# A change to a kernel

A Trainium2 kernel in raw Bass. Each change is traced through the code before it is run; then its result is given, and at the end why.

## The inputs

From the reference program:

~~~python
D_MODEL = 1024
BATCH = 1
SEQ = 256
DEPTH = 1
HEAD_DIM = 64
DIL_GROUPS = ((128, 1), (512, 4), (2048, 16))
A_HEADS_PER_GROUP = 4
A_HEADS = A_HEADS_PER_GROUP * len(DIL_GROUPS)
A_OUT = A_HEADS_PER_GROUP * HEAD_DIM
B_HEADS = 4
B_V_DIM = 2 * HEAD_DIM
B_OUT = B_HEADS * B_V_DIM
C_HEADS = 4
C_OUT = C_HEADS * HEAD_DIM
IDX_HEADS = 8
IDX_DIM = 64
TOPK_MAX = 256
D_FF = 2816
NUM_BUCKETS = 32
MAX_DISTANCE = 2048
BIAS_HEADS = A_HEADS + B_HEADS + C_HEADS
Q_BLOCK = 128
RMS_EPS = 1e-6
A_QKV_COLS = 3 * A_HEADS * HEAD_DIM
B_QK_COLS = 4 * B_HEADS * HEAD_DIM
B_V_COLS = B_HEADS * B_V_DIM
C_COLS = C_HEADS * HEAD_DIM + 2 * HEAD_DIM
IDX_COLS = IDX_HEADS * IDX_DIM + IDX_DIM + IDX_HEADS
GATE_COLS = 3 * D_MODEL
N_IN = A_QKV_COLS + B_QK_COLS + B_V_COLS + C_COLS + IDX_COLS + GATE_COLS
CTX_LEN = 256
GRID_W = 64
HY_WIDTH = 512
HY_BANDS = 16
HY_EMB = 2 * HY_BANDS + 1
HY_FILTER_ORDER = 64
HY_DECAY_TARGET = 1e-2
HY_DECAY_SHORT = 0.3
HY_DECAY_LONG = 1.5
def setup_inputs(seed=0):
    out = dict(first_inputs(seed))
    for name, value in second_inputs(seed + 1).items():
        if name != "x":
            out[name + "_2"] = value
    return out
def setup_inputs(seed=0):
    import zlib
    import numpy as np
    out = dict(_drawn_inputs(seed))
    spreads = {}
    factors = {'diff_lambda': 3.464,
     'hy_conv_b_2': 3.187,
     'hy_ffn_b1_2': 4.201,
     'hy_ffn_b2_2': 2.736,
     'hy_freq_2': 7.518,
     'rw_ln_b_2': 7.163}
    for name, (base, spread) in spreads.items():
        noise = np.random.default_rng([zlib.crc32(name.encode()), seed]).standard_normal(out[name].shape)
        drawn = base * np.exp(spread * noise) if base else spread * noise
        out[name] = jnp.asarray(drawn.astype(out[name].dtype))
    for name, factor in factors.items():
        out[name] = (out[name] * factor).astype(out[name].dtype)
    return out
~~~

## The kernel

This version passes the check below. Parts that the changes do not touch are left out, as marked.

~~~python
import math
from contextlib import ExitStack
import concourse.bass as bass
import numpy as np
from concourse import mybir
P = 128
T = 256
TT = T // P
D = 1024
KC = D // P
D_FF = 2816
FC = D_FF // P
# ... lines 13 to 24 left out
HYC, RWC = HY_COLS // P, RW_COLS // P
# ... lines 26 to 129 left out
def with_splits(split, tiles, after):
    for k, i in enumerate(tiles):
        split(i)
        if k >= 2:
            after(k - 2)
    for k in range(max(0, len(tiles) - 2), len(tiles)):
        after(k)
def product3(nc, out, lhs, rhs, start, stop, shared=False):
# ... lines 138 to 143 stand in the diff
        for t in range(TT):
            nc.scalar.activation(xn[:, t], src[:, t], ACT.Square, accum_out=ss[:, t:t + 1]).then_inc(S["squares"], 1)
        eng.wait_ge(S["mean"], 1)
        nc.scalar.activation(ss[:, 4:6], ss[:, 2:4], ACT.Sqrt).then_inc(S["root"], 1)
    def dve(eng, ch):
        eng.wait_ge(S["squares"], TT)
        nc.vector.tensor_scalar(ss[:, 2:4], ss[:, 0:2], 1.0 / D, EPS, ALU.mult, ALU.add).then_inc(S["mean"], 1)
# ... lines 151 to 166 left out
    def pe(eng):
        for q in range(4):
# ... lines 169 to 173 left out
            for k in range(4):
                kk = 4 * half + k
                mm = nc.tensor.transpose(ps[:, q % 2, k * P:k * P + P], xn[:, t, kk * P:kk * P + P], g.ident[:])
# ... lines 177 to 179 left out
class Normed:
    def __init__(self, nc, g, S, src, xn, j):
        self.nc, self.g, self.S, self.src, self.xn, self.j = nc, g, S, src, xn, j
# ... lines 183 to 200 left out
    def pe(self, pe, q):
        t, half = q // 2, q % 2
        for k in range(4):
            kk = 4 * half + k
            mm = self.nc.tensor.transpose(self.g.ps[:, q, k * P:k * P + P], self.xn[:, t, kk * P:kk * P + P], self.g.ident[:])
        mm.then_inc(self.S["n_turned"], 1)
    def place(self, part, q):
        t, half = q // 2, q % 2
        return self.g.xt2[part][:, 4 * half:4 * half + 4, P * t:P * t + P]
# ... lines 210 to 226 left out
class Entry:
    order = [(0, 0), (1, 0), (0, 1), (1, 1)]
    def __init__(self, nc, g, S, src, gain, pair, first):
        self.nc, self.g, self.S, self.src, self.gain, self.pair, self.first = nc, g, S, src, gain, pair, first
    def quarter(self, q, k):
        t, half = self.order[q]
        kk = 4 * half + k
        return (self.g.ps[:, 4 + q, k * P:k * P + P], self.gain[:, kk:kk + 1],
                self.pair[0][:, kk, P * t:P * t + P], self.pair[1][:, kk, P * t:P * t + P])
    def pe(self, pe):
        for q, (t, half) in enumerate(self.order):
            for k in range(4):
# ... lines 239 to 244 stand in the diff
        nc, g, S = self.nc, self.g, self.S
        split_hi(nc, g, act, self.first)
        for q in range(4):
            act.wait_ge(S["turned"], q + 1)
            for k in range(4):
                ps, gain, hi, lo = self.quarter(q, k)
                ins = nc.scalar.activation(hi, ps, ACT.Copy, scale=gain)
# ... lines 252 to 258 left out
        nc, g, S = self.nc, self.g, self.S
# ... lines 260 to 271 left out
def setup_phase(nc, g, I):
    with ExitStack() as ctx:
        S = Sems(nc, ctx, "setup")
# ... lines 275 to 310 left out
        def _(sp):
            sp.dma_start(g.ident[:], I["k_ident"]).then_inc(S["ident"], 16)
# ... lines 313 to 321 left out
        def _(pe):
            pe.wait_ge(S["ident"], 16)
            pe.wait_ge(S["rows"], n_rows)
            nc.tensor.transpose(g.ps[:, 0, 0:NA], rows[0:NA, 0, :], g.ident[0:NA, 0:NA])
            for h in range(2):
                nc.tensor.transpose(g.ps[:, 3, 12 * h:12 * h + 12], paired(wide[:])[:, 0, h], g.ident[0:12, 0:12])
            nc.tensor.transpose(g.ps[:, 1, 0:NB], rows[0:NB, 1, :], g.ident[0:NB, 0:NB]).then_inc(S["cols"], 1)
# ... lines 329 to 350 left out
def ffn_phase(nc, g, name, gain_row, beside=None):
    with ExitStack() as ctx:
        S = Sems(nc, ctx, name)
        side = beside(S, ctx, name) if beside else None
# ... lines 355 to 359 left out
        xt, ps = g.xt2, g.ps
# ... lines 361 to 375 left out
        def _(sp):
            if side:
                side.start_loads(sp)
                for k in range(2 * pairs):
                    load_tiles(g, sp, first + k + R + 1)
                    side.load(sp, k)
                side.load_context(sp)
            load_tiles(g, sp, down0 + pairs + R)
            if side:
                side.store(sp)
        @block.tensor
        def _(pe):
            entry.pe(pe)
            for k in range(2 * pairs):
                m, u = k // 2, k % 2
                if side:
                    side.pe(pe, k)
                w = split_pair(g, pe, first + k, KC)
                bank = ps[:, 2 * (m % 2) + u, :]
                if m >= 2 and u == 0:
                    pe.wait_ge(S["hid"], m - 1)
                if k == 0:
                    for c in range(KC):
                        if c % 4 == 0:
                            entry.pe_half(pe, c // 4)
                        for f in range(2):
                            mm = product3(nc, bank[:, T * f:T * f + T], [x[:, c, P * f:P * f + P] for x in w],
# ... lines 403 to 405 left out
                for f in range(2):
# ... lines 407 to 411 left out
                    for c in range(KC):
                        mm = product3(nc, bank[:, T * f:T * f + T], [x[:, c, P * f:P * f + P] for x in w],
                                      [x[:, c, :] for x in xt], c == 0, c == KC - 1)
                mm.then_inc(g.split_used, 1)
            for m in range(pairs):
                w = split_pair(g, pe, down0 + m, 2)
                if m == 0:
                    pe.wait_ge(S["rstd_copied"], 1)
                    if side:
                        side.pe_read(pe)
                pe.wait_ge(S["hid"], m + 1)
                if side:
                    side.pe_down(pe, m, S["hid"], pairs)
                for c in range(2):
                    f = 2 * m + c
                    for t in range(TT):
                        for n in range(2):
# ... lines 429 to 434 stand in the diff
            if side:
                side.act_start(act)
            def gate(k):
                if side:
                    side.act(act, k) if k < 2 * pairs else side.act_down(act, k - 2 * pairs)
                if k >= 2 * pairs or k % 2:
                    return
# ... lines 442 to 445 left out
            if side:
                side.act_end(act)
        @block.gpsimd
        def _(pool):
            if side:
                side.pool_start(pool)
            pool.wait_ge(S["rstd_copied"], 1)
            for m in range(pairs):
                if side and m == 5:
                    side.pool(pool)
                pool.wait_ge(S["silu"], m + 1)
                nc.gpsimd.tensor_tensor(both(silu[:, m % 2]), both(silu[:, m % 2]), per_token(rstd), ALU.mult).then_inc(S["weighed"], 1)
            if side:
                side.normed.pool(pool)
        @block.vector
        def _(dve):
# ... lines 462 to 464 left out
            for t in range(TT):
                nc.vector.tensor_scalar(diag[:, t], g.ident[:], g.ss[:, 6 + t:7 + t], None, ALU.mult).then_inc(S["diag"], 1)
# ... lines 467 to 469 left out
            def evacuate(k):
                if k >= 2 * pairs:
                    if side:
                        side.dve_down(dve, ch, k - 2 * pairs)
                    return
                m = k // 2
                if side:
                    side.dve(dve, ch, k)
# ... lines 478 to 494 left out
class Gates:
    def __init__(self, nc, g, S, pr, parts, i0, n):
        self.nc, self.g, self.S, self.pr, self.parts, self.i0, self.n = nc, g, S, pr, parts, i0, n
    def sem_of(self, own, of_tiles, q):
        m, r = q // 4, q % 4
        return (of_tiles, self.i0 + m + 1) if r == 3 else (self.S[own], 3 * m + r + 1)
    def weights(self, q):
        i = self.i0 + q // 4
        n = 2 * (self.g.stream.src[i][0] // KC)
        return self.g.ring[:, i % R, n * (q % 4):n * (q % 4) + n], [x[:, q % 2, 0:n] for x in self.parts]
    def hi(self, act, q):
        ring, (hi, lo) = self.weights(q)
        if q % 4 == 0:
            wait_tile(self.g, act, self.i0 + q // 4)
# ... lines 509 to 516 left out
    def pe(self, pe, q):
# ... lines 518 to 522 left out
        for k in range(2):
            c = 2 * (q % 4) + k
            for t in range(TT):
                mm = product3(self.nc, self.g.ps[:, 7, 256 * t:256 * t + n], [x[:, c, P * t:P * t + P] for x in self.g.xt2],
                              [x[:, k] for x in parts], c == 0 and t == 0, c == KC - 1, shared=True)
        mm.then_inc(self.sem_of("gate_used", self.g.split_used, q)[0], 1)
    def copy_out(self, act, m):
        i = self.i0 + m
        wait_used(self.g, act, i)
        n = self.g.stream.src[i][0] // KC
        c0 = N_IN - 256 * (self.n - m) + (256 - self.g.stream.src[self.i0 + self.n - 1][0] // KC)
# ... lines 534 to 543 left out
def mixer_phase(nc, g):
    with ExitStack() as ctx:
        S = Sems(nc, ctx, "mix")
# ... lines 547 to 549 left out
        ps = g.ps
# ... lines 551 to 553 left out
        with ExitStack() as inner:
            S1 = Sems(nc, inner, "mixin")
            split_buffers(nc, inner, g, "mixin")
            entry = Entry(nc, g, S1, g.x, g.va[:, ROW_A["mix_norm"]:ROW_A["mix_norm"] + KC], g.xt2, in0)
# ... lines 558 to 591 left out
def mixer_attention(nc, g, pr, gate0, n_gates):
    with ExitStack() as ctx:
        S = Sems(nc, ctx, "att")
        def sb(name, shape):
            return ctx.enter_context(nc.sbuf_tensor(name, shape, F32))
        ps = g.ps
# ... lines 598 to 601 left out
        with ExitStack() as inner:
# ... lines 603 to 696 left out
            def _(pe):
# ... lines 698 to 703 left out
                for q, i in enumerate(order):
# ... lines 705 to 714 left out
                    for t in range(TT):
                        src = twice[:, t, int(c0 > C_COL + 256), :] if single else pr[:, t, c0:c0 + P]
                        mm = nc.tensor.transpose(ps[:, q % 4, P * t:P * t + P], src, g.ident[:])
# ... lines 718 to 734 left out
def index_scores(nc, g, pr, qt, score, gates):
    with ExitStack() as ctx:
        S = Sems(nc, ctx, "idx")
# ... lines 738 to 741 left out
        ps = g.ps
# ... lines 743 to 745 left out
        def _(sp):
            load_tiles(g, sp, gates.i0 + 3 + R)
# ... lines 748 to 816 left out
def softmax_units(nc, g, pr, qt, score, keep, gates):
    with ExitStack() as ctx:
        S = Sems(nc, ctx, "sm")
# ... lines 820 to 825 left out
        ps, o = g.ps, g.o
# ... lines 827 to 853 left out
        def _(sp):
            load_tiles(g, sp, gates.i0 + gates.n + R)
# ... lines 856 to 860 left out
        def _(pe):
# ... lines 862 to 875 left out
            def turn(i):
# ... lines 877 to 880 left out
                for j in range(n_turn[u]):
                    for kt in range(t + 1):
                        n = (t + 1) * j + kt
                        mm = nc.tensor.transpose(ps[:, 4 + n // 4, P * (n % 4):P * (n % 4) + P],
                                                 lg[:, i % 2, j, P * kt:P * kt + P], g.ident[:])
                mm.then_inc(S["turned"], 1)
            def outputs(i):
# ... lines 888 to 891 left out
                for j in range(n_turn[u]):
                    for kt in range(t + 1):
# ... lines 894 to 899 left out
                        last = n == 3 * (t + 1) - 1 if joint else kt == t
                        mm = nc.tensor.matmul(ps[:, 6, c:c + w], pt[:, i % 2, n, :], v, start=first, stop=last)
                mm.then_inc(S["o_ps"], 1)
            scores(0)
            for i in range(len(steps)):
                if i % 2 == 0 and i + 2 < len(steps):
                    scores(i // 2 + 1)
                turn(i)
# ... lines 908 to 1034 left out
def column_product(nc, g, pe, i, bank, entry=None):
    w = split_pair(g, pe, i, KC)
    n = w[0].shape[2]
    if entry:
        for c in range(KC):
            if c % 4 == 0:
                entry.pe_half(pe, c // 4)
            for t in range(TT):
                mm = product3(nc, bank[:, 256 * t:256 * t + n], [x[:, c, P * t:P * t + P] for x in g.xt2],
# ... lines 1044 to 1046 left out
    for t in range(TT):
        for c in range(KC):
            mm = product3(nc, bank[:, 256 * t:256 * t + n], [x[:, c, P * t:P * t + P] for x in g.xt2],
                          [x[:, c, :] for x in w], c == 0, c == KC - 1)
    mm.then_inc(g.split_used, 1)
def turn_rows(nc, g, pe, S, src, dst_name, n, bank0=0):
    q = 0
    for t in range(TT):
        for half in range(n // 4):
            if q >= 2:
                pe.wait_ge(S[dst_name], q - 1)
            for k in range(4):
                kk = 4 * half + k
                mm = nc.tensor.transpose(g.ps[:, bank0 + q % 2, P * k:P * k + P], src[:, t, P * kk:P * kk + P], g.ident[:])
# ... lines 1061 to 1066 left out
def turned_hi(nc, g, act, S, pair, dst_name, n, bank0=0):
# ... lines 1068 to 1070 left out
def turned_lo(nc, g, dve, S, pair, dst_name, n, bank0=0):
# ... lines 1072 to 1076 left out
def mixer_out(nc, g, pr):
    with ExitStack() as ctx:
        S = Sems(nc, ctx, "mo")
        def sb(name, shape):
            return ctx.enter_context(nc.sbuf_tensor(name, shape, F32))
        ps, o = g.ps, g.o
# ... lines 1083 to 1090 left out
        def turned_o(part, q):
            x = g.xt2[part][:, :, P * (q % 2):P * (q % 2) + P]
# ... lines 1093 to 1095 left out
        def turned_y(part, q):
            return (g.xt2[part][:, 4 * (q % 2):4 * (q % 2) + 4, P * (q // 2):P * (q // 2) + P],
# ... lines 1098 to 1100 left out
        def summed(bank, t):
            return ps[:, bank + 2 * t:bank + 2 * t + 2, :].rearrange("p b n -> p (b n)")
# ... lines 1103 to 1150 left out
        def _(dve):
# ... lines 1152 to 1161 left out
            def gate(branch, t, dst, bank):
# ... lines 1163 to 1167 left out
                return v.tensor_tensor(dst, summed(bank, t), gate_of(branch, t), ALU.mult)
# ... lines 1169 to 1215 left out
        def _(pe):
            def turn(src, t, chunks, bank, turned):
                for n, k in enumerate(chunks):
                    mm = nc.tensor.transpose(ps[:, bank, P * n:P * n + P], src[:, t, P * k:P * k + P], g.ident[:])
                mm.then_inc(S[turned], 1)
            def part(i, t, k0, bank, first, last):
                w = split_pair(g, pe, i, 2)
                for n_chunk in range(2):
                    for n in range(2):
                        mm = product3(nc, ps[:, bank + 2 * t + n, :], [x[:, k0 + n_chunk, P * t:P * t + P] for x in g.xt2],
                                      [x[:, n_chunk, 512 * n:512 * n + 512] for x in w], first and n_chunk == 0, last and n_chunk == 1)
                return mm
            for t in range(TT):
                turn(o, t, (0, 1, 6, 7), t, "ot_turned")
# ... lines 1230 to 1233 left out
            for t in range(TT):
                turn(o, t, range(2, 6), 2 + t, "ot_turned")
# ... lines 1236 to 1244 left out
            for half in range(2):
                turn(y, 0, range(4 * half, 4 * half + 4), half, "yt_turned")
# ... lines 1247 to 1250 left out
            for half in range(2):
                turn(y, 1, range(4 * half, 4 * half + 4), 2 + half, "yt_turned")
# ... lines 1253 to 1261 left out
def token_product(nc, g, pe, lhs, i0, n_tiles, k0=0):
    for m in range(n_tiles):
        w = split_pair(g, pe, i0 + m, 2)
# ... lines 1265 to 1271 left out
def tile_product(nc, g, pe, lhs, i, t, k, first, last):
    w = split_pair(g, pe, i, 2)
    for c in range(2):
        for n in range(2):
            mm = product3(nc, g.ps[:, 4 + 2 * t + n, :], [x[:, k + c, P * t:P * t + P] for x in lhs],
                          [x[:, c, 512 * n:512 * n + 512] for x in w], first and c == 0, last and c == 1)
    return mm
def allocate(nc, ctx, g):
    def sb(name, shape):
        return ctx.enter_context(nc.sbuf_tensor(name, shape, F32))
    g.ps = ctx.enter_context(nc.psum_tensor("ps", [P, 8, 512], F32))
    g.bias_stored = ctx.enter_context(nc.semaphore("bias_stored"))
    g.ring = sb("ring", [P, R, WT])
    g.ident, g.va, g.vb = sb("ident", [P, P]), sb("va", [P, NA]), sb("vb", [P, NB])
# ... lines 1286 to 1290 left out
    g.xt2 = [ctx.enter_context(nc.sbuf_tensor(f"xt_{part}", [P, KC, T], F32R)) for part in ("hi", "lo")]
# ... lines 1292 to 1309 left out
def first_block(nc, g, I, ctx, dump=None):
# ... lines 1311 to 1324 left out
def constants():
    ident = np.eye(P, dtype=np.float32)
# ... lines 1327 to 1343 left out
    return {"k_ident": ident, "k_flip": np.ascontiguousarray(ident[::-1]), "k_onehot": onehot, "k_dmask": dmask.astype(np.float32), "k_causal": causal.astype(np.float32)}
CH = 32
NCH = T // CH
PAIRS = 4
# ... lines 1348 to 1351 left out
TPE = 3 * KC
ER = 16
EXPERTS_PER_TURN = 2
# ... lines 1355 to 1369 left out
class Modulation:
# ... lines 1371 to 1375 left out
        self.nc, self.g, self.I, self.S, self.ps = nc, g, I, S, g.ps
# ... lines 1377 to 1398 left out
        I, S = self.I, self.S
# ... lines 1400 to 1419 left out
    def load_sums(self, sp):
        S = self.S
        for i in range(2):
            sp.wait_ge(S[f"mod_stored{i}"], 16 * self.n_tiles)
        sp.wait_ge(S["spectrum"], 5)
# ... lines 1425 to 1437 left out
        S = self.S
# ... lines 1439 to 1441 left out
    def pe(self, pe, k):
        S, ps, mm_, fz = self.S, self.ps, self.nc.tensor.matmul, self.fz
# ... lines 1444 to 1481 left out
        if self.SPEC <= k < self.SPEC + 4:
            j = k - self.SPEC
            pe.wait_ge(S["spectrum"], j + 1)
            for t in range(TT):
                side = self.fsum if j < 2 else self.fdiff
                mm = mm_(ps[:, 7, :], fz[:, t, P * j:P * j + P], side[:, t], start=t == 0, stop=t == TT - 1)
            mm.then_inc(S["spec_ps"], 1)
    def pe_read(self, pe):
        pe.wait_ge(self.S["mod_rows"], self.n_tiles)
        pe.wait_ge(self.S["spectrum"], 5)
# ... lines 1492 to 1498 left out
    def pe_down(self, pe, m, hid, n_hid):
        if m == 2:
            pe.wait_ge(hid, n_hid)
            pe.wait_ge(self.S["mod_back"], 48)
            for h in range(2):
                for j in range(4):
                    self.nc.tensor.matmul(self.ps[:, 0, 96 + 8 * h:104 + 8 * h], paired(self.pair_sums[:, j])[:, 0, h],
                                          self.g.ident[0:8, 0:8], start=j == 0, stop=j == 3)
            for j in range(4):
                mm = self.nc.tensor.matmul(self.ps[:, 0, 0:96], self.sums[:, j, :], self.g.ident[0:96, 0:96], start=j == 0, stop=j == 3)
# ... lines 1509 to 1536 left out
    def pe_post(self, pe):
        pe.wait_ge(self.S["n_scaled"], 4)
        pe.wait_ge(self.S["post"], 2)
        self.nc.tensor.transpose(self.ps[0:2 * KC, 3, 0:P], self.post[:].rearrange("p j k -> p (j k)"), self.g.ident[:]
# ... lines 1541 to 1545 left out
        S, nc, g = self.S, self.nc, self.g
# ... lines 1547 to 1549 left out
    def act(self, act, k):
        S, nc = self.S, self.nc
# ... lines 1552 to 1560 left out
        if self.TAPS <= k < self.TAPS + 4:
# ... lines 1562 to 1564 left out
            nc.scalar.activation(self.decay[:, t, HY_W * n:HY_W * n + HY_W], self.side(j), ACT.Abs).then_inc(S["abs"], 1)
    def side(self, j):
# ... lines 1567 to 1571 left out
        S, tt = self.S, self.nc.gpsimd.tensor_tensor
# ... lines 1573 to 1580 left out
    def dve(self, dve, ch, k):
        S, g, ps, v, arg, k2 = self.S, self.g, self.ps, self.nc.vector, self.arg, self.k2
# ... lines 1583 to 1595 left out
        if self.TAPS <= k < self.TAPS + 4:
# ... lines 1597 to 1601 left out
            v.tensor_tensor(self.side(j), ps[:, 7, :], self.decay[:, t, HY_W * n:HY_W * n + HY_W], ALU.mult).then_inc(S["tap"], 1)
# ... lines 1603 to 1605 left out
        if k == self.LAST:
            dve.wait_ge(S["last_ps"], 1)
            dve.wait_ge(S["inorm"], 1)
            v.tensor_tensor(g.ny[0:1], ps[0:1, 7, :], self.inorm[0:1, :], ALU.mult).then_inc(S["spectrum"], 1)
        if self.SPEC <= k < self.SPEC + 4:
            j = k - self.SPEC
            dve.wait_ge(S["spec_ps"], j + 1)
            v.tensor_tensor(g.hs[:, j], ps[:, 7, :], self.inorm[:], ALU.mult).then_inc(S["spectrum"], 1)
        if k == 15:
            dve.wait_ge(S["sides"], 1)
    def dve_end(self, dve, ch):
        S, g, v = self.S, self.g, self.nc.vector
# ... lines 1618 to 1627 left out
        dve.wait_ge(S["mod_read"], 1)
        for j, (m, name) in enumerate(((2, "norm1_post_2"), (5, "norm2_post_2"))):
            v.tensor_tensor(self.post[:, j], m3[:, KC * m:KC * m + KC, 0], col(g, name, 0, KC), ALU.mult).then_inc(S["post"], 1)
        for j, (m, r, norm) in enumerate(((1, 0, "norm1_pre_2"), (1, 1, "norm1_pre_2"))):
            ch.add(v.scalar_tensor_tensor(g.scale[:, j, :], m3[:, KC * m:KC * m + KC, r], 1.0, col(g, norm, 0, KC), ALU.add, ALU.mult))
        for j, (m, r) in enumerate(((0, 0), (0, 1))):
            ch.add(v.tensor_copy(g.shift[:, j, :], m3[:, KC * m:KC * m + KC, r]))
# ... lines 1635 to 1641 stand in the diff
            w = split_pair(g, pe, i, KC)
        if n >= banks:
            pe.wait_ge(S["fcopied"], n - banks + 1)
        for k in range(KC):
            mm = product3(nc, g.ps[:, n % banks, 0:T], [y[:, k, s:s + P] for y in w], [y[:, k, :] for y in x],
                          k == 0, k == KC - 1)
        if n % 2 or n == n_chunks - 1:
            mm.then_inc(g.split_used, 1)
        else:
            mm.then_inc(S["even_chunk"], 1)
        if n in after:
            after[n](pe)
def wait_feature(g, eng, S, i0, n, last):
    if n % 2 or n == last:
        wait_used(g, eng, i0 + n // 2)
# ... lines 1657 to 1669 left out
class UnitKeys:
    def __init__(self, nc, g, I, S, sb, keys, banks, squares=None):
        self.nc, self.g, self.I, self.S, self.keys, self.banks = nc, g, I, S, keys, banks
        self.squares, self.norm = squares or sb("key_squares", [P, PAIRS, T]), sb("key_norm", [RW_HEADS, 2, T])
        self.sum, self.back = sb("head_sum", [P, PAIRS * RW_HEADS]), sb("head_back", [RW_HEADS, RW_WIDTH])
    def load(self, sp):
        sp.dma_start(self.sum[:], self.I["k_headsum"]).then_inc(self.S["key_consts"], 16)
        sp.dma_start(self.back[:], self.I["k_headback"]).then_inc(self.S["key_consts"], 16)
# ... lines 1678 to 1684 left out
    def pe_sums(self, pe):
        pe.wait_ge(self.S["key_consts"], 32)
        pe.wait_ge(self.S["key_squares"], 1)
        for c in range(PAIRS):
            mm = self.nc.tensor.matmul(self.g.ps[0:RW_HEADS, self.banks[0], 0:T], self.sum[:, RW_HEADS * c:RW_HEADS * c + RW_HEADS],
                                       self.squares[:, c], start=c == 0, stop=c == PAIRS - 1)
        mm.then_inc(self.S["key_sums"], 1)
    def dve_sums(self, dve):
        dve.wait_ge(self.S["key_sums"], 1)
        self.nc.vector.tensor_scalar(self.norm[:, 0], self.g.ps[0:RW_HEADS, self.banks[0], 0:T], 1e-24, None, ALU.max
# ... lines 1695 to 1701 left out
    def pe_back(self, pe):
        pe.wait_ge(self.S["key_inverse"], 1)
        for c in range(PAIRS):
            mm = self.nc.tensor.matmul(self.g.ps[:, self.banks[1] + c // 2, T * (c % 2):T * (c % 2) + T], self.back[:, P * c:P * c + P],
                                       self.norm[:, 0], start=True, stop=True)
        mm.then_inc(self.S["key_back"], 1)
    def dve_units(self, dve):
# ... lines 1709 to 1711 left out
        return self.nc.vector.scalar_tensor_tensor(kk, kk, -1.0, self.g.ps[:, self.banks[1]:self.banks[1] + 2, :].rearrange("p b n -> p (b n)"),
                                                   ALU.mult, ALU.mult)
def context_phase(nc, g, I, z):
    with ExitStack() as ctx:
        S = Sems(nc, ctx, "ctx")
# ... lines 1717 to 1720 left out
        units = UnitKeys(nc, g, I, S, sb, z[:, 4:8], (5, 6))
        split_buffers(nc, ctx, g, "ctx")
        i0 = g.stream.first["w_state"]
        tiles = range(i0, i0 + 5)
        block = ctx.enter_context(nc.Block(no_gpsimd_drain=True))
        @block.sync
        def _(sp):
            units.load(sp)
            load_tiles(g, sp, i0 + 5)
            load_lora(g, sp, I, 0)
# ... lines 1731 to 1737 stand in the diff
            pool.wait_ge(S["keys_mixed"], PAIRS)
            units.pool(pool)
        @block.scalar
        def _(act):
            for dst, name in ((g.masks[:].rearrange("p d n -> p (d n)"), "k_masks"), (g.blkmask[:], "k_blkmask"), (g.pat[:], "k_pat"),
                              (g.blk16[:].rearrange("p d n -> p (d n)"), "k_blk16"), (g.restart[:], "k_restart"), (g.ident2[:], "k_ident2")):
                act.dma_start(dst, I[name]).then_inc(S["consts"], 16)
            def copy_out(k):
                for n in range(2 * k, min(2 * k + 2, 9)):
                    wait_feature(g, act, S, i0, n, 8)
# ... lines 1748 to 1752 left out
                if k == 2:
                    act.wait_ge(S["keys_mixed"], PAIRS)
                    units.act_squares(act)
                if k == 3:
                    units.act_root(act)
# ... lines 1758 to 1763 left out
        def _(dve):
            ch = Chain(dve, S["dve"])
            def mix(k):
# ... lines 1767 to 1779 left out
                if k == 3:
                    units.dve_sums(dve)
                    units.dve_inverse(dve)
                if k == 4:
                    units.dve_units(dve)
            with_splits(lambda i: split_lo(nc, g, dve, i), tiles, mix)
            dve.wait_ge(S["normed"], TT)
def project_phase(nc, g, I, z, zh, yh):
    with ExitStack() as ctx:
        S = Sems(nc, ctx, "proj2")
# ... lines 1790 to 1794 left out
        units = UnitKeys(nc, g, I, S, sb, z[:, 4:8], (3, 6), zt[:].rearrange("p t n -> p (t n)").rearrange("p (c n) -> p c n", c=PAIRS))
        split_buffers(nc, ctx, g, "proj")
        ps, hs = g.ps, g.hs
        i0 = g.stream.first["w_in_2"]
        nf, banks = HYC + RWC, 3
        tiles = range(i0, i0 + nf // 2)
# ... lines 1801 to 1803 left out
        def _(sp):
# ... lines 1805 to 1807 left out
            units.load(sp)
            load_lora(g, sp, I, 0)
            load_tiles(g, sp, i0 + nf // 2 + R)
        @block.tensor
        def _(pe):
            mm_ = nc.tensor.matmul
            def turn(pe):
                pe.wait_ge(S["z"], 1)
                for t in range(TT):
                    for c in range(4):
                        mm = nc.tensor.transpose(ps[:, 4 + t, P * c:P * c + P], zh[:, 4 + c, P * t:P * t + P], g.ident[:])
                mm.then_inc(S["zturn"], 1)
            def spectrum(pe):
# ... lines 1821 to 1830 left out
            def key_sums(pe):
                pe.wait_ge(S["ny"], 1)
                units.pe_sums(pe)
            def back(pe, h):
                pe.wait_ge(S["ys"], h + 1)
                for c in (2 * h, 2 * h + 1):
                    out = ps[:, 4 + h, T * (c % 2):T * (c % 2) + T]
                    for k in range(4):
                        mm_(out, ys[:, k, P * c:P * c + P], gi[:, k, :], start=k == 0, stop=False)
                    mm = mm_(out, ny[0:1, P * c:P * c + P], alt[0:1, :], start=False, stop=True)
                mm.then_inc(S["conv"], 1)
            def last(pe):
# ... lines 1843 to 1849 stand in the diff
            nc.gpsimd.tensor_tensor(zh[:, 4:8], zh[:, 4:8], zh[:, 8:12], ALU.mult).then_inc(S["z"], 1)
            pool.wait_ge(S["mixed"], 16)
            units.pool(pool)
        @block.scalar
        def _(act):
            def copy_out(k):
                for n in (2 * k, 2 * k + 1):
                    wait_feature(g, act, S, i0, n, nf - 1)
                    if n >= 4:
                        act.wait_ge(S["mixed"], n - 3)
                    nc.scalar.copy(raw[:, n % 4, :], ps[:, n % banks, 0:T]).then_inc(S["fcopied"], 1)
# ... lines 1861 to 1864 left out
                if k == 8:
                    act.wait_ge(S["mixed"], 16)
                    act.wait_ge(S["zspec"], 1)
                    units.act_squares(act)
                if k == 10:
                    units.act_root(act)
# ... lines 1871 to 1874 left out
        def _(dve):
# ... lines 1876 to 1905 left out
            def after(k):
                mix(2 * k)
                if k == 12:
                    ch(units.dve_units(dve))
# ... lines 1910 to 1917 left out
                if k == 9:
                    units.dve_sums(dve)
                if k == 10:
                    units.dve_inverse(dve)
# ... lines 1922 to 1924 left out
            with_splits(lambda i: split_lo(nc, g, dve, i), tiles, after)
# ... lines 1926 to 1940 left out
def recurrence_inputs(nc, g, I, z, ar, bk, tok, pc, store, part, st, ctx_only, name, d):
    with ExitStack() as ctx:
        S = Sems(nc, ctx, name + "i")
# ... lines 1944 to 1949 left out
        ps, kk = g.ps, g.kk
        turn0 = 2 if d else 6
        before = States(nc, g, S, store, part, st, ctx_only, 0) if d else None
# ... lines 1953 to 1960 left out
        first, last = (CH - 1, 0) if d else (0, CH - 1)
# ... lines 1962 to 1968 left out
        def _(pe):
# ... lines 1970 to 1972 left out
                                 z[0:64, 12, :], start=True, stop=True).then_inc(S["lora_w"], 1)
                mm = nc.tensor.matmul(ps[:, 4 + c // 2, T * (c % 2):T * (c % 2) + T], g.lora[64:P, P * c:P * c + P],
                                      z[64:P, 12, :], start=True, stop=True)
            mm.then_inc(S["lora"], 1)
            if d:
                for n in range(NCH):
                    before.pe_step(pe, n)
# ... lines 1980 to 1985 stand in the diff
                        pe.wait_ge(S["tokcopy"], q - 1)
                    for c in range(PAIRS):
                        src = (v_[:, c], ar[:, c, 0], ebk[:, 0, c], ebk[:, 1, c])[j][:, P * t:P * t + P]
                        mm = nc.tensor.transpose(ps[:, turn0 + q % 2, P * c:P * c + P], src, g.ident[:])
                    mm.then_inc(S["tokturn"], 1)
                    q += 1
        @block.scalar
        def _(act):
# ... lines 1994 to 2005 left out
            nc.scalar.activation(pc[:], chunked(cum[:])[:, :, :, last], ACT.Exp, scale=DECAY).then_inc(S["exp"], 1)
# ... lines 2007 to 2079 left out
def recurrence_chunks(nc, g, ar, bk, tok, pc, store, part, ctx_only, name, d):
    with ExitStack() as ctx:
        def sb(nm, shape):
            return ctx.enter_context(nc.sbuf_tensor(f"{name}c_{nm}", shape, F32))
        S = Sems(nc, ctx, name + "c")
        ps, v = g.ps, nc.vector
# ... lines 2086 to 2114 left out
        def bank(h4, r):
# ... lines 2116 to 2118 left out
        def spread_places(s, r):
            first, k0, n = {1: (0, 0, 8), 2: (P, 0, 8), 3: (P, 1, 4), 4: (0, 0, 4)}[r]
            return (ps[:, bank(s, r), first:first + CH * n].rearrange("p (m j) -> p m j", j=CH),
# ... lines 2122 to 2128 left out
        def _(pe):
            mm_ = nc.tensor.matmul
            for (t, h4), r, n in order():
                s, out = h4, ps[:, bank(h4, r), :]
# ... lines 2133 to 2160 left out
                elif r == 2:
# ... lines 2162 to 2166 left out
                    for c in range(4):
                        mm_(out[group(c), P:2 * P], eye, g.ident[:], start=False, stop=True)
                    for c in range(4):
                        mm = mm_(out[group(c), 2 * P:3 * P], b2[:, c], spread[:, s, 0, c], start=True, stop=True)
                elif r == 3:
# ... lines 2172 to 2176 left out
                    for hs in range(4):
                        mm = mm_(out[group(hs), P:2 * P], eye, g.ident[:], start=False, stop=True)
# ... lines 2179 to 2212 left out
        def slots(h4, r):
            return ps[:, bank(h4, r), 0:4 * wide].rearrange("p (h n) -> p h n", h=4)
# ... lines 2215 to 2290 left out
        def _(dve):
# ... lines 2292 to 2294 left out
            for (t, h4), r, n in order():
# ... lines 2296 to 2300 left out
                flat = ps[:, bank(h4, r), :]
# ... lines 2302 to 2352 left out
        self.nc, self.g, self.S, self.store, self.part, self.st, self.ctx_only, self.d = nc, g, S, store, part, st, ctx_only, d
# ... lines 2354 to 2357 left out
        nc, S, st, ps, part = self.nc, self.S, self.st, self.g.ps, self.part
# ... lines 2359 to 2403 left out
                else:
                    self.nc.vector.tensor_copy(dst, src)
def recurrence_states(nc, g, store, part, st, ctx_only, name, d):
    with ExitStack() as ctx:
        S = Sems(nc, ctx, name + "s")
        states = States(nc, g, S, store, part, st, ctx_only, d)
        normed = Normed(nc, g, S, g.x, g.xn, 0) if ctx_only else None
# ... lines 2411 to 2416 stand in the diff
                    normed.pe(pe, n)
        if normed:
            @block.scalar
            def _(act):
                for q in range(4):
                    normed.act_hi(act, q)
        @block.vector
# ... lines 2424 to 2433 left out
def merge_phase(nc, g, I, z, yh, store):
    with ExitStack() as ctx:
        S = Sems(nc, ctx, "mg")
# ... lines 2437 to 2448 left out
        ps, v = g.ps, nc.vector
        i0, hy0, rw0, out0 = (g.stream.first[n] for n in ("w_gates", "hy_proj", "rw_proj", "w_out_2"))
# ... lines 2451 to 2453 left out
        def branch_rows(part, t):
            return (g.xt2[part][:, PAIRS:2 * PAIRS, P * t:P * t + P], ps[:, 1 + t, :].rearrange("p (c n) -> p c n", c=PAIRS))
# ... lines 2456 to 2465 left out
        def turned_mixed(part, q):
            return (g.xt2[part][:, 4 * (q % 2):4 * (q % 2) + 4, P * (q // 2):P * (q // 2) + P],
# ... lines 2468 to 2470 left out
        def wait_sum(eng, t, last, n):
            if t:
                wait_used(g, eng, last)
            else:
                eng.wait_ge(S["first_tile"], n)
        @block.tensor
        def _(pe):
            mm_ = nc.tensor.matmul
            def turn(t):
                for half in range(2):
                    for k in range(4):
# ... lines 2482 to 2487 stand in the diff
                column_product(nc, g, pe, i0 + i, ps[:, i % 2, :])
            pe.wait_ge(S["consts"], 80)
            pe.wait_ge(S["slg"], 1)
            pe.wait_ge(S["q"], 1)
            pe.wait_ge(S["gates"], 8)
            for t in range(TT):
                mm_(ps[:, 2 + t, :], slg[:, P * t:P * t + P], gup[:], start=True, stop=True)
                for c in range(PAIRS):
                    mm = mm_(ps[:, 0, 8 * t + 2 * c:8 * t + 2 * c + 2], q[:, c, P * t:P * t + P], hsel[:], start=True, stop=True)
            mm.then_inc(S["rwgate"], 1)
            pe.wait_ge(S["yh"], 1)
            token_product(nc, g, pe, g.xt2, hy0, 2)
            pe.wait_ge(S["yrw"], 1)
            for t in range(TT):
# ... lines 2502 to 2507 stand in the diff
                mm = tile_product(nc, g, pe, g.xt2, rw0, t, PAIRS, True, False)
                if t:
                    mm.then_inc(g.split_used, 1)
                    pe.wait_ge(S["mixed"], 1)
                    turn(0)
                mm = tile_product(nc, g, pe, g.xt2, rw0 + 1, t, PAIRS + 2, False, True)
                mm.then_inc(g.split_used, 1) if t else mm.then_inc(S["first_tile"], 1)
            pe.wait_ge(S["mt"], 1)
            tile_product(nc, g, pe, g.xt2, out0, 0, 0, True, False)
            pe.wait_ge(S["mixed"], 2)
            turn(1)
            tile_product(nc, g, pe, g.xt2, out0 + 1, 0, 2, False, False)
            pe.wait_ge(S["mt"], 3)
            tile_product(nc, g, pe, g.xt2, out0, 1, 0, True, False).then_inc(g.split_used, 1)
            tile_product(nc, g, pe, g.xt2, out0 + 1, 1, 2, False, False).then_inc(g.split_used, 1)
            pe.wait_ge(S["mt"], 4)
            tile_product(nc, g, pe, g.xt2, out0 + 2, 0, 4, False, False)
            tile_product(nc, g, pe, g.xt2, out0 + 3, 0, 6, False, True).then_inc(S["first_tile"], 1)
            tile_product(nc, g, pe, g.xt2, out0 + 2, 1, 4, False, False).then_inc(g.split_used, 1)
            tile_product(nc, g, pe, g.xt2, out0 + 3, 1, 6, False, True).then_inc(g.split_used, 1)
        @block.scalar
        def _(act):
            def gate(i):
                wait_used(g, act, i0 + i)
                nc.scalar.activation(gates[:, :, 256 * i:256 * i + 256],
                                     ps[:, i % 2, :].rearrange("p (t n) -> p t n", t=TT), ACT.Sigmoid).then_inc(S["gates"], 1)
            for k in range(10):
                split_hi(nc, g, act, i0 + k)
# ... lines 2536 to 2542 left out
            nc.scalar.copy(g.xt2[0][:, 0:4], yh[:]).then_inc(S["yh_hi"], 1)
# ... lines 2544 to 2566 left out
        def _(dve):
            ch = Chain(dve, S["dve"])
            for i in range(3):
                split_lo(nc, g, dve, i0 + i)
# ... lines 2571 to 2581 left out
            for i in (3, 4):
                split_lo(nc, g, dve, i0 + i)
# ... lines 2584 to 2591 left out
            for i in range(5, 10):
                split_lo(nc, g, dve, i0 + i)
            dve.wait_ge(S["yh_hi"], 1)
            v.tensor_tensor(g.xt2[1][:, 0:4], yh[:], g.xt2[0][:, 0:4].bitcast(F32), ALU.subtract).then_inc(S["yh"], 1)
# ... lines 2596 to 2660 left out
def router_phase(nc, g, I, xet, mt, aff):
    with ExitStack() as ctx:
        S = Sems(nc, ctx, "rt")
# ... lines 2664 to 2672 left out
        ps, v = g.ps, nc.vector
        gain, shift = g.scale[:, 2, :], g.shift[:, 2, :]
        block = ctx.enter_context(nc.Block(no_gpsimd_drain=True))
        @block.sync
        def _(sp):
            sp.dma_start(rw[:].rearrange("p (j h) e -> p j (h e)", h=2), I["router_w_2"][0].rearrange("(j p h) e -> p j (h e)", p=P, h=2)
                         ).then_inc(S["consts"], 16)
            sp.dma_start(iota[:], I["k_iota"]).then_inc(S["consts"], 16)
            load_expert_pair(nc, g, sp, I, 0, 0, None)
            for j in range(R + 2, ER + 2, 2):
# ... lines 2683 to 2694 stand in the diff
            for t in range(TT):
# ... lines 2696 to 2709 stand in the diff
                if k >= 4:
                    pe.wait_ge(S["xet"], k - 3)
                for t in range(TT):
                    for n, x in enumerate((xn_hi, xn_lo)):
                        mm = nc.tensor.matmul(ps[:, k % 4, :], paired(x[:, t])[:, k // 2, k % 2], pick[:, t].rearrange("p e s -> p (e s)"),
                                              start=t == 0 and n == 0, stop=t == TT - 1 and n == 1)
                mm.then_inc(S["gathered"], 1)
# ... lines 2717 to 2768 left out
def expert_phase(nc, g, I, xet, mt, aff, out_dram):
    with ExitStack() as ctx:
        S = Sems(nc, ctx, "ex")
# ... lines 2772 to 2778 left out
        ps, v = g.ps, nc.vector
        used = g.ex_used
        block = ctx.enter_context(nc.Block(no_gpsimd_drain=True))
        turn = EXPERTS_PER_TURN * TPE
        def loaded(ee, n):
            return ee * (16 * turn // ER) + 16 * ((n - 2) // ER + 1)
        @block.sync
        def _(sp):
            sp.dma_start(post[:], g.post_dram[0:1, 1].to_broadcast([P, D])).then_inc(S["post"], 16)
            for n in range(ER + 2, turn, 2):
                sp.wait_ge(used, n - ER + 2)
                load_expert_pair(nc, g, sp, I, n // TPE, n % TPE, n)
            with sp.Fori(1, NE // EXPERTS_PER_TURN) as ee:
                for n in range(0, turn, 2):
                    sp.wait_ge(used, ee * turn + (n - ER + 2))
# ... lines 2794 to 2799 left out
        def _(pe):
# ... lines 2801 to 2804 left out
            def expert(ee, i, first=False):
# ... lines 2806 to 2819 left out
                for t in range(TT):
                    mm = nc.tensor.transpose(ps[:, 6, P * t:P * t + P], wsel[:, t].rearrange("p q s -> p (q s)"), g.ident[:])
# ... lines 2822 to 2824 left out
                for c in range(4):
                    cols = hid[:].rearrange("s (p h) -> s h p", h=4)[:, c, :]
                    mm = nc.tensor.transpose(ps[:, 6, P * c:P * c + P], cols, g.ident[:])
# ... lines 2828 to 2870 left out
        def _(dve):
# ... lines 2872 to 2893 left out
            for t in range(TT):
# ... lines 2895 to 2898 left out
                bank = ps[:, 2 * t:2 * t + 2, :].rearrange("p b n -> p (b n)")
                ch(v.scalar_tensor_tensor(tmp[:, t], bank, ss[:, 4 + t:5 + t], post[:], ALU.mult, ALU.mult))
                v.tensor_tensor(g.x[:, t], g.x[:, t], tmp[:, t], ALU.add).then_inc(S["done"], 1)
def second_block(nc, g, I, out_dram, dump=None):
# ... lines 2903 to 2994 left out
    g.I = I
# ... lines 2996 to 3009 left out
    arrays, I = {}, {}
# ... lines 3011 to 3013 left out
        I[name] = nc.dram_tensor(f"in_{name}", a.shape, mybir.dt.from_np(a.dtype), kind="ExternalInput").ap()
    for name, a in (constants() | constants_2()).items():
        arrays[name] = a
        I[name] = nc.dram_tensor(name, a.shape, mybir.dt.from_np(a.dtype), kind="ExternalInput").ap()
# ... lines 3018 to 3021 left out
~~~

## The check

Each version is built for the chip and then run in the instruction-level simulator with its race detector on. The run must end, and the outputs must be finite and agree with the reference within bounds. A version can fail by a data race, a semaphore race, a deadlock, NaN or inf, wrong values, a read of memory that it has not written, or a refusal by the build. The simulator fills memory that was never written with NaN and refuses most reads of bytes that still belong to an earlier tile. The race detector takes semaphore waits and drains, with what follows from them, as order. Queue order serves between TensorE's matmuls and transposes, except in the row-tile case below; on another engine it does not order a compute instruction's write after an earlier compute instruction's read, whatever the distance. It also counts as data races, when nothing orders them, two engines on one PSUM bank and 32-partition quadrant, reads included; two matmuls from different row tiles of one tiling mode into one bank and quadrant; and two Pool instructions in which different Q7 cores both read or both write the same 16 partitions, the cores being counted from each operand's start partition. A wait on an engine's compute instruction covers its earlier compute instructions. Most reads of SBUF or PSUM bytes last written under another tensor's name are refused, padding included.

## Change 1, to the kernel above

~~~diff
--- before.py
+++ after.py
@@ -138,6 +138,9 @@
     nc.tensor.matmul(out, lhs[0], rhs[0], start=start, stop=False, skip_group_check=shared)
     nc.tensor.matmul(out, lhs[0], rhs[1], start=False, stop=False, skip_group_check=shared)
     return nc.tensor.matmul(out, lhs[1], rhs[0], start=False, stop=stop, skip_group_check=shared)
+def keep_busy(nc, g, bank, n):
+    for _ in range(n):
+        nc.tensor.matmul(g.ps[:, bank, 0:P], g.ident[:], g.ident[:], start=True, stop=True)
 def rms_transposed(g, nc, S, src, dst, gain, shift):
     xn, ss, ps = g.xn, g.ss, g.ps
     def act(eng):
@@ -239,6 +242,7 @@
                 kk = 4 * half + k
                 mm = self.nc.tensor.transpose(self.quarter(q, k)[0], self.src[:, t, kk * P:kk * P + P], self.g.ident[:])
             mm.then_inc(self.S["turned"], 1)
+        keep_busy(self.nc, self.g, 3, 7)
     def pe_half(self, pe, half):
         pe.wait_ge(self.S["xt"], 2 * half + 2)
     def act(self, act):
@@ -429,6 +433,7 @@
                             mm = product3(nc, ps[:, 4 + 2 * t + n, :], [x[:, c, P * t:P * t + P] for x in hidden(m)],
                                           [x[:, c, 512 * n:512 * n + 512] for x in w], f == 0, f == FC - 1)
                 mm.then_inc(g.split_used, 1)
+            keep_busy(nc, g, 3, 8)
         @block.scalar
         def _(act):
             entry.act(act)
@@ -1635,7 +1640,8 @@
         v.tensor_scalar(g.ika[:], col(g, "rw_k_a_2", 0, PAIRS), -1.0, 1.0, ALU.mult, ALU.add)
         ch(v.scalar_tensor_tensor(g.own[:], col(g, "rw_mu_2", 0, RWC), -1.0, col(g, "rw_mu_2", RWC, RWC), ALU.mult, ALU.subtract))
         ch(v.tensor_scalar(g.own[:], g.own[:], 1.0, None, ALU.add))
-def feature_product(g, nc, pe, S, i0, n_chunks, x, banks=4, after={}):
+def feature_product(g, nc, pe, S, i0, n_chunks, x, banks=4, after={}, idle=0):
+    keep_busy(nc, g, 7, idle)
     for n in range(n_chunks):
         i, s = i0 + n // 2, P * (n % 2)
         if n % 2 == 0:
@@ -1731,7 +1737,7 @@
             load_tiles(g, sp, i0 + 5 + R)
         @block.tensor
         def _(pe):
-            feature_product(g, nc, pe, S, i0, 9, g.xt2, after={7: units.pe_sums, 8: units.pe_back})
+            feature_product(g, nc, pe, S, i0, 9, g.xt2, after={7: units.pe_sums, 8: units.pe_back}, idle=22)
         @block.gpsimd
         def _(pool):
             normed.pool(pool)
@@ -1843,7 +1849,7 @@
                 back(pe, 1)
                 units.pe_back(pe)
             feature_product(g, nc, pe, S, i0, nf, g.xt2, banks,
-                            after={11: turn, 13: spectrum, 18: key_sums, 21: lambda pe: back(pe, 0), 24: last})
+                            after={11: turn, 13: spectrum, 18: key_sums, 21: lambda pe: back(pe, 0), 24: last}, idle=8)
         @block.gpsimd
         def _(pool):
             pool.wait_ge(S["mixed"], 8)
@@ -1980,6 +1986,8 @@
             q = 0
             for j in range(d, 4):
                 if j:
+                    if d == 0:
+                        keep_busy(nc, g, 0, (10, 5, 0)[j - 1])
                     pe.wait_ge(S["ready"], j)
                 for t in range(TT):
                     if q >= 2:
@@ -2411,6 +2419,7 @@
         block = ctx.enter_context(nc.Block(no_gpsimd_drain=True))
         @block.tensor
         def _(pe):
+            keep_busy(nc, g, 7, 9)
             for n in range(NCH):
                 states.pe_step(pe, n)
                 if normed and n < 4:
@@ -2482,6 +2491,7 @@
                         kk = 4 * half + k
                         mm = nc.tensor.transpose(ps[:, 2 * t + half, P * k:P * k + P], mixed[:, t, P * kk:P * kk + P], g.ident[:])
                     mm.then_inc(S["mt_turned"], 1)
+            keep_busy(nc, g, 7, 10)
             for i in range(8):
                 if i >= 2:
                     pe.wait_ge(S["gates"], i - 1)
@@ -2502,6 +2512,7 @@
                 for c in range(PAIRS):
                     mm = nc.tensor.transpose(ps[:, 1 + t, P * c:P * c + P], y[:, t, P * c:P * c + P], g.ident[:])
             mm.then_inc(S["yturn"], 1)
+            keep_busy(nc, g, 3, 6)
             pe.wait_ge(S["yt"], 2)
             for t in range(TT):
                 pe.wait_ge(S["hy_read"], t + 1)
@@ -2683,12 +2694,14 @@
                 load_expert_pair(nc, g, sp, I, 0, j, j)
         @block.tensor
         def _(pe):
+            keep_busy(nc, g, 7, 14)
             for t in range(TT):
                 pe.wait_ge(S["normed"], t + 1)
                 for k in range(KC):
                     mm = nc.tensor.transpose(ps[:, k // 2, T * (k % 2) + P * t:T * (k % 2) + P * t + P],
                                              paired(g.xn[:, t])[:, k // 2, k % 2], g.ident[:])
             mm.then_inc(S["turned"], 1)
+            keep_busy(nc, g, 7, 4)
             pe.wait_ge(S["xt_early"], 2)
             pe.wait_ge(S["xt_late"], 2)
             pe.wait_ge(S["consts"], 32)
@@ -2696,14 +2709,17 @@
                 for k in range(KC):
                     mm = nc.tensor.matmul(ps[:, 4, NE * t:NE * t + NE], xt[:, k, P * t:P * t + P], rw[:, k], start=k == 0, stop=k == KC - 1)
             mm.then_inc(S["logits"], 1)
+            keep_busy(nc, g, 7, 5)
             pe.wait_ge(S["aff"], 1)
             for t in range(TT):
                 mm = nc.tensor.transpose(ps[0:NE, 5, P * t:P * t + P], aff[:, t], g.ident[:])
             mm.then_inc(S["afft"], 1)
+            keep_busy(nc, g, 7, 26)
             pe.wait_ge(S["slots"], 1)
             for t in range(TT):
                 mm = nc.tensor.transpose(ps[:, 6, NE * t:NE * t + NE], sel[:, 0, P * t:P * t + P], g.ident[0:NE, 0:NE])
             mm.then_inc(S["slott"], 1)
+            keep_busy(nc, g, 7, 4)
             pe.wait_ge(S["pick"], TT)
             pe.wait_ge(S["xn_lo"], TT)
             for k in range(KC):
~~~

### Trace

1. The hunks in order:
 - A new `keep_busy` issues n matmuls of `g.ident` by `g.ident` into columns 0:128 of one bank, start and stop both true.
 - `Entry.pe` ends with 7 into bank 3.
 - The PE queue of `ffn_phase` ends with 8 into bank 3.
 - `feature_product` gains `idle`, issued into bank 7 before its loop: 22 in `context_phase`, 8 in `project_phase`.
 - `recurrence_inputs`, d == 0 only: 10, 5, 0 into bank 0 before the `ready` waits.
 - `recurrence_states` begins with 9 into bank 7.
 - `merge_phase`: 10 into bank 7, later 6 into bank 3.
 - `router_phase`: 14, 4, 5, 26, 4 into bank 7.
 No semaphore, buffer or shape is added.

2. Is the new matmul legal? `g.ident` is [128, 128] F32 in SBUF. The output is 128 fp32 columns, 512 bytes, inside one 2 KiB bank of `g.ps`. K and M are both 128, so it is a full-array tile and no differing row tiles arise from it. `sp.dma_start(g.ident[:], I["k_ident"])` writes the operand and the PE waits `ident` >= 16 in the setup phase, before every new use. The operand is legal and written.

3. Can start=True spoil a partial sum? The Trainium skill's PSUM page says such a matmul clears the has_written bits over the whole bank in the quadrants written, so an open group in that bank would lose its sum. At each site the target bank must therefore hold neither an open group nor unread data.

4. `Entry.pe`: its quarters go to `ps[:, 4 + q, ...]`, banks 4 to 7, and bank 3 takes the filler. In `ffn_phase` the weights use `2 * (m % 2) + u`: m=0 uses banks 0 and 1, and bank 3 is first needed at m=1, u=1. That later product starts with c == 0 and start true, on the same PE queue, in order. `Entry.act` reads only 4 + q. No reader of bank 3 exists yet within the phase. In the mixer the entry also stands at the head of the phase, before its first column product. Closed by the bank numbers.

5. End of the FFN: pairs is 22 / 2 = 11. The output groups live in banks 4 + 2t + n, that is 4 to 7; f == 21 stops them. Bank 3 last held hidden m=9, u=1. The last trip waits `hid` >= 11, which covers the evacuation of m=9. The output read at the end touches 4 to 7 only, so the main path is clear.

6. Does the side work use bank 3 there? `Normed.pe` writes bank q, q=3 included, and `pe_post` transposes into `ps[0:2 * KC, 3, 0:P]` after `n_scaled` >= 4 and `post` >= 2. The transposed rows must then be read by ACT or DVE. If that read were still open at the filler, it would be a race in bank 3, quadrant 0. `with_splits` runs `after(k - 2)` following split k, so the split of tile 10, which PE awaits at m=10, lies behind side steps up to 7 on both engines. Steps 8 to 10 and `act_end` would not be covered by it. The trip that calls `pe_post` and the reader's place are among left-out lines. The printed lines neither order nor break this; it stays the main open risk.

7. `feature_product` in `context_phase`: products use n % 4, banks 0 to 3. `units` has banks (5, 6), and `pe_back` writes 6 + c // 2, banks 6 and 7, only at n == 8. The filler precedes n == 0. In `project_phase` banks=3, `turn` uses 4 and 5 at n=11, `units` (3, 6) reaches 7 in the last hook. Bank 7 has no reader at the start. All are later on the same PE queue, so order is given.

8. `recurrence_inputs`, d == 0: turn0 = 6, so transposes go to 6 and 7; the second lora product goes to 4 and 5. At j=0 there are trips q=0 and q=1 with no wait. At j=1 ten fillers go to bank 0 before `ready` >= 1; at j=2 five; at j=3 none. Where does the first lora product (`lora_w`) land? Its output expression is left out. It needs two banks, so it is 0-1 or 2-3. In banks 0-1, ACT's read would be unordered with the filler, because no wait stands between. For d == 1 the turns use 2 and 3 but start at j=1 behind `ready`, so banks 2-3 for the lora are also consistent with the passing code. The printed lines do not decide. The second group of five has `ready` >= 1 before it.

9. `recurrence_states`: the fillers stand before `states.pe_step(pe, 0)`. Whatever bank the steps use, their products follow on PE and nothing in this block has been produced for a reader to take. Normed uses banks 0 to 3. No conflict inside the phase.

10. `merge_phase`, first site: column products use i % 2, and bank 7 is first written by `token_product` afterwards. Second site: bank 3 had `slg` times `gup` for t=1 (`ps[:, 2 + t, :]`). The PE waits `yrw` >= 1 before transposing `y` for both t, and y for t=1 depends on that gate. The same wait lets the old code overwrite bank 2. `branch_rows` reads 1 + t, banks 1 and 2, while bank 3 is filled. The token sums stay in 4 to 7. `turn(1)` writes bank 3 later on PE. Closed by the `yrw` wait.

11. `router_phase`: token turns occupy k // 2, banks 0 to 3; logits bank 4; `afft` bank 5; slots bank 6; gathering k % 4. Bank 7 appears nowhere in the printed PE code, so all 53 fillers have no reader and no open group beside them. They wait on nothing.

12. Deadlock and counts: `keep_busy` returns nothing, so `mm` keeps naming the instruction it did. No wait value moves. The results of fillers are never read on any printed line.

13. Weighing: legality, semaphores and most banks close. Two places rest on unprinted lines: bank 3 after `pe_post`, and bank 0 beside the first lora product. The riskiest access is the FFN tail into bank 3, closed for the main path by `hid` >= 11. The site-specific choice of banks, and of `d == 0`, fits free banks wherever the lines are visible. The forecast is a pass, with a data race as the alternative.

Verdict before the run: it passes the check (chance of passing: 64 in 100).

### Result

The version failed with a data race.

~~~text
PsumBankConflict: PSUM bank conflict (core 0): PE WRITE(ps) and the earlier Activation READ(ps) both use PSUM bank 3, partitions 0-31, and nothing orders them: the earlier instruction is Activation instruction #456 and engine PE is only synchronized with Activation instructions through #455.
Prior Instruction I-8028 : ACT TensorCopy wait:S[ffn2_post_turned]>=1 out=[dt.float32@ffn2_post_rows_set:[[128, 16], [1, 128]]] in=[dt.float32@ps_set+1536:[[4096, 16], [1, 128]]]  update:S[ffn2_post_rows]++1
Current Instruction I-7774 :  PE Matmult out=[dt.float32@ps_set+1536:[[4096, 128], [1, 128]]] in=[dt.float32@ident_set:[[128, 128], [1, 128]], dt.float32@ident_set:[[128, 128], [1, 128]]] start_tensor_calc=True stop_tensor_calc=True tile_size=(128, 128) tile_position=(0, 0) 
  Fi
~~~

## Trying a fix

Step 6 found it: I-8028, ACT's copy of the rows turned by `pe_post`, reads bank 3 as Activation #456; the tail filler I-7774 is synchronized through #455 only. The filler must wait for that copy's own increment, `post_rows`, wherever the side work exists.

~~~diff
--- before.py
+++ after.py
@@ -434,4 +434,6 @@
                                           [x[:, c, 512 * n:512 * n + 512] for x in w], f == 0, f == FC - 1)
                 mm.then_inc(g.split_used, 1)
+            if side:
+                pe.wait_ge(side.S["post_rows"], 1)
             keep_busy(nc, g, 3, 8)
         @block.scalar
~~~

The increment sits on the reading instruction, so the wait orders the filler after #456. PE has already issued the transpose that the copy awaits and the last output product, so no cycle is visible. The wait assumes that every `side` raises `post_rows`; another kind would deadlock. All eight fillers remain. The larger risk is a second race that this one hid, bank 0 beside the first lora product of `recurrence_inputs`. Chance of passing: 77 in 100.

The patched version passed the check.

The run confirms that the added order removes the race, and also that the wait is met; the patched version was not run on a chip. It cures the fault and keeps the eight fillers, giving up their overlap with ACT's copy. "must wait" is too strong: a bank free of readers would also do. For the phase in the message, I-8028's printed update of `ffn2_post_rows` already showed the increment; that every `side` raises it was an assumption about left-out lines. That PE has issued the transpose before the new wait was in the message too: I-8028, whose wait for `ffn2_post_turned` had been met, came before the filler; the run, which ends, bears it out. The feared race on bank 0 did not show.

## Why change 1 failed

The rule comes from the check, and the Trainium skill's PSUM page agrees: two engines on one bank and 32-partition quadrant need an order. A TensorE write that meets a ScalarE read raises `PSUM_COLLISION` and mostly corrupts the read. A filler that ran first would leave an identity product in place of the turned rows. A chip is exposed, depending on timing (not run). The call of `pe_post` is not printed. Before the change the printed PE products of the down loop wrote banks 4 to 7, and `pe_down` at m == 2 wrote bank 0, so no printed line of that loop wrote bank 3.

The trace in hindsight. Step 6 found the right pair, asked the right question and left it undecided; step 13 then listed it as resting on unprinted lines and still forecast a pass. Step 6 also never looked at where `post` is incremented. `dve_end` prints `v.tensor_tensor(self.post[:, j], ...).then_inc(S["post"], 1)`, and `pe_post` waits `post` >= 2. So `pe_post` follows work placed in a method named for the end of the DVE stream. `act_end` stands after the whole ACT loop, and the filler adds no wait of its own. The place of `act_end` and the missing wait made the race much the likelier reading.

Step 12 says that "The results of fillers are never read on any printed line". That holds, but it does not settle the question: what matters is whether the bank that a filler overwrites still has a reader, and in bank 3 the transposed rows have one in the same bytes. The other open place, step 8's bank 0 beside the first lora product, stays unchanged in the patched version, which passed, so the simulator found no fault there.

To carry over. When dummy matmuls are appended to a PE queue, find every ACT or DVE access to that bank and its quadrants that may still be open in any variant of the phase, optional side work included. For example, order the dummy matmuls against it, by a PE wait that covers it directly or through another engine, or choose a bank that has no such access and no open group. An earlier wait on the same engine covers only instructions up to that point.
